# A change to a kernel

A Trainium2 kernel in raw Bass. Each change is traced through the code before it is run; then its result is given, and at the end why.

## The inputs

From the reference program:

~~~python
D_MODEL = 1024
BATCH = 1
SEQ = 512
DEPTH = 1
DEC_BATCH = 8
DEC_SEQ = 4
PAST_LEN = 4096
PAGE_SIZE = 128
MLA_HEADS = 8
QK_NOPE_DIM = 64
QK_ROPE_DIM = 32
V_HEAD_DIM = 64
Q_LORA_RANK = 384
KV_LORA_RANK = 256
KV_CACHE_DIM = KV_LORA_RANK + QK_ROPE_DIM
ROPE_THETA = 10000.0
MLA_SCALE = (QK_NOPE_DIM + QK_ROPE_DIM) ** -0.5
Q_BLOCK = 128
LRU_WIDTH = D_MODEL // 2
LRU_BLOCKS = 8
LRU_BLOCK_DIM = LRU_WIDTH // LRU_BLOCKS
LRU_C = 8.0
CONV_WIDTH = 4
MIX_OUT = MLA_HEADS * V_HEAD_DIM + LRU_WIDTH
IN_PROJ_DIM = Q_LORA_RANK + KV_LORA_RANK + QK_ROPE_DIM + 2 * LRU_WIDTH
IN_SPLITS = (Q_LORA_RANK, Q_LORA_RANK + KV_LORA_RANK, Q_LORA_RANK + KV_LORA_RANK + QK_ROPE_DIM,
             Q_LORA_RANK + KV_LORA_RANK + QK_ROPE_DIM + LRU_WIDTH)
N_MEM = 256
MEM_HEADS = 4
MEM_HEAD_DIM = D_MODEL // MEM_HEADS
D_FF = 4 * D_MODEL
EPS = 1e-6
F32 = jnp.float32
kernel_name = "hybrid_mla_rglru_memory_decode_step"
~~~

The reference program's inputs, by name, type and shape:

~~~text
x_prompt: float32 [1, 512, 1024]
x_sample: float32 [8, 4, 1024]
cache_mla: float32 [1, 320, 128, 288]
cache_mem_k: float32 [1, 8, 256, 4, 256]
cache_mem_v: float32 [1, 8, 256, 4, 256]
state_lru_h: float32 [1, 8, 512]
state_conv: float32 [1, 8, 3, 512]
page_table: int32 [8, 32]
mem_prompt: float32 [1, 256, 1024]
norm_mix_g: float32 [1, 1024]
w_in: float32 [1, 1024, 1696]
q_norm_g: float32 [1, 384]
w_q_up: float32 [1, 384, 768]
kv_norm_g: float32 [1, 256]
w_uk: float32 [1, 256, 8, 64]
w_uv: float32 [1, 256, 8, 64]
conv_w: float32 [1, 4, 512]
conv_b: float32 [1, 512]
lru_w_a: float32 [1, 8, 64, 64]
lru_b_a: float32 [1, 512]
lru_w_x: float32 [1, 8, 64, 64]
lru_b_x: float32 [1, 512]
lru_lambda: float32 [1, 512]
w_out: float32 [1, 1024, 1024]
norm_mem_g: float32 [1, 1024]
mem_norm_g: float32 [1, 1024]
w_mem_q: float32 [1, 1024, 1024]
w_mem_k: float32 [1, 1024, 1024]
w_mem_v: float32 [1, 1024, 1024]
w_mem_o: float32 [1, 1024, 1024]
norm_mlp_g: float32 [1, 1024]
w_up: float32 [1, 1024, 4096]
w_down: float32 [1, 4096, 1024]
final_norm_g: float32 [1024]
~~~

## The kernel

This version passes the check below. Parts that the changes do not touch are left out, as marked.

~~~python
import concourse.bass as bass
from concourse import mybir
from contextlib import ExitStack
F32 = mybir.dt.float32
F32R = mybir.dt.float32r
I32 = mybir.dt.int32
U32 = mybir.dt.uint32
ALU = mybir.AluOpType
ACT = mybir.ActivationFunctionType
AX = mybir.AxisListType.X
D, TP, BD, TD = 1024, 512, 8, 4
TS = BD * TD
T = TP + TS
# ... lines 14 to 16 left out
H, DN, DR, DV = 8, 64, 32, 64
QR, CR = 384, 256
ROW = CR + DR
# ... lines 20 to 27 left out
MEM_SCALE = float(MD ** -0.5)
A_N = 4 * H
NH = 2 * BD
# ... lines 31 to 59 left out
def build(nc, x_prompt, x_sample, cache_mla, cache_mem_k, cache_mem_v, state_lru_h, state_conv, page_table,
# ... lines 61 to 67 left out
    with ctx:
# ... lines 69 to 72 left out
        def at(name, shape, dt, offset):
            return nc.alloc_sbuf_tensor_at(name, shape, dt, offset=offset)
# ... lines 75 to 82 left out
        ident = keep("ident", [128, 128])
# ... lines 84 to 107 left out
        P0 = top[0]
# ... lines 109 to 118 left out
        pg = [at(f"pg{r}", [128, 16, ROW], F32, o) for r, o in enumerate((P0, W0, P0 + 18432, P0 + 36864))]
        M0 = P0 + 36864
# ... lines 121 to 140 left out
        q = at("q", [128, H, T], F32, Q0)
# ... lines 142 to 154 left out
        sqb = [at(f"sqb{j}", [128, 2, T], F32, o) for j, o in enumerate((M0 + 34816, M0 + 43520))]
        Kb = at("Kb", [128, 4, TP], F32, M0)
        vn = at("vn", [128, 4, 512], F32, M0 + 8192)
# ... lines 158 to 167 stand in the diff
        sn = at("sn", [128, 2, 2], F32, M0 + 37312)
        nmn = at("nmn", [128, 2], F32, M0 + 37344)
        pTs = at("pTs", [128, 512], F32, M0 + 37440)
# ... lines 171 to 177 stand in the diff
        ctxh = at("ctxh", [128, NH, CR], F32, Q0)
        pnT = at("pnT", [32, 256], F32, Q0 + 16384)
        ml = at("ml", [32, 2, 9, BD], F32, M0 + 18432)
        wt = at("wt", [32, 9, BD], F32, M0 + 19072)
        mx = at("mx", [32, BD], F32, M0 + 19456)
# ... lines 183 to 185 left out
        ctxa = at("ctxa", [128, 2, BD, 32], F32, M0 + 23808)
# ... lines 187 to 189 left out
        kv = [at(f"kv{i}", [128, 2, D], F32, o) for i, o in enumerate(
            [P0 + 8192 * i for i in range(4)] + [M0 + 16384 + 8192 * i for i in range(3)])]
        kv7 = [at(f"kv7{m}", [128, D], F32, o) for m, o in enumerate((P0 + 32768, R0))]
# ... lines 193 to 206 left out
        gps = ctx.enter_context(nc.psum_tensor("gps", [128, 4, 512], F32))
        aux = ctx.enter_context(nc.psum_tensor("aux", [128, 4, 512], F32))
# ... lines 209 to 217 left out
        pool_set = sem("pool_set")
# ... lines 219 to 222 left out
        nx_hi, nx_lo, nx_sq, nx_acc, nx_ps, nx_var, nx_rt = (
            sem(f"nx_{s}") for s in ("hi", "lo", "sq", "acc", "ps", "var", "rt"))
# ... lines 225 to 232 left out
        q_raw, q_swap, q_rope, q_ok = sem("q_raw"), sem("q_swap"), sem("q_rope"), sem("q_ok")
        row_T, row_ev, row_out = sem("row_T"), sem("row_ev"), [sem("row_out0"), sem("row_out1")]
        v_ok, k_rope, k_ok = sem("v_ok"), sem("k_rope"), sem("k_ok")
        at_s, at_nm, at_exp, at_p, at_T, at_pT, at_pv, at_hi, at_lo = (
            sem(f"at_{s}") for s in ("s", "nm", "exp", "p", "T", "pT", "pv", "hi", "lo"))
        wk_T, wk_ev, ql_ps, ql_ok = sem("wk_T"), sem("wk_ev"), sem("ql_ps"), sem("ql_ok")
        page_in = [sem(f"page_in{r}") for r in range(4)]
        g_rope = sem("g_rope")
        idx_ok = sem("idx_ok")
        new_pe, new_dve, new_act = sem("new_pe"), sem("new_dve"), sem("new_act")
        g_T, g_ta, g_td, g_S, g_max, g_exp, g_PT, g_pe, g_V, g_cb = (
            sem(f"g_{s}") for s in ("T", "ta", "td", "S", "max", "exp", "PT", "pe", "V", "cb"))
# ... lines 245 to 278 left out
        def _(sp):
            sp.dma_start(ident[:, :], t_ident).then_inc(ident_in, 16)
# ... lines 281 to 283 left out
            def load_unit(u, src, n):
# ... lines 285 to 287 left out
                sp.dma_start(wraw[:, u % 2, 0:n].rearrange("p (k n) -> p k n", k=k), src).then_inc(raw_in[u % 2], 16)
            for i in range(2):
                load_unit(i, win_v[:, :, IN_COLS[i]:IN_COLS[i] + 128], 1024)
            sp.wait_ge(pool_set, 2)
# ... lines 292 to 299 left out
            def load_tables(g):
                for t, src in ((cosT, t_cos), (sinT, t_sin), (swap, t_swap)):
                    sp.dma_start(t[32 * g:32 * g + 32, :], src).then_inc(const_in, 16)
# ... lines 303 to 305 left out
            for i in range(2, 14):
# ... lines 307 to 309 left out
                if i == 7:
                    for t, src in ((causal[:, :], t_causal), (newmask[:, :, :], t_new)):
                        sp.dma_start(t, src).then_inc(const_in, 16)
# ... lines 313 to 338 left out
            def place_rope(a):
                sp.wait_ge(q_rope, 2 * a + 2)
                for j in range(4):
                    sp.dma_start(q[64:96, 4 * a + j, :], qr[32 * j:32 * j + 32, a, :]).then_inc(q_ok, 16)
            def store_conv(first, end):
                for b in range(first, end):
                    sp.dma_start(conv_sample[0, b], tnat[16 + TD * b + 1:16 + TD * b + 4, :]).then_inc(y_out, 16)
# ... lines 346 to 355 left out
            sp.wait_ge(at_lo, 4)
            sp.dma_start(wuv[:, :, :], wuv_v).then_inc(side_in, 16)
            def load_kv(n):
                src = by_pairs(cache_mem_k[0, n] if n < 8 else cache_mem_v[0, n - 8])
                if n % 8 < 7:
                    sp.dma_start(kv[n % 8][:, :, :], src).then_inc(kv_in[n % 8], 16)
                else:
                    for m in range(2):
                        sp.dma_start(kv7[m][:, :], src[:, m, :]).then_inc(kv_in[7], 16)
            sp.wait_ge(g_V, NH - 2)
            for i in range(2):
                load_unit(U_OUT + i, wout_v[:, :, 128 * i:128 * i + 128], 1024)
            sp.wait_ge(g_V, NH)
# ... lines 369 to 401 left out
            sp.wait_ge(y_out, 16 * (1 + 3 + BD + 5))
        @block.gpsimd
        def _(pool):
            nc.gpsimd.memset(ones[:, :], 1.0).then_inc(pool_set, 1)
            nc.gpsimd.memset(lw[:, :, :, :], 0.0).then_inc(pool_set, 1)
            nc.gpsimd.iota(lane[:, :], [[0, 1]], channel_multiplier=1).then_inc(pool_set, 1)
# ... lines 408 to 416 left out
            def split_first():
                pool.wait_ge(raw_in[0], 16)
                for z in range(2):
                    part = slice(512 * z, 512 * z + 512)
# ... lines 421 to 425 left out
            def split_rest(u):
                slot = u % 2
                pool.wait_ge(raw_in[slot], 16 * (u // 2 + 1))
                for z in range(2):
                    part = slice(512 * z, 512 * z + 512)
                    pool.wait_ge(w_hi, 2 * (u - U_MK) + z + 1)
                    ins = nc.gpsimd.tensor_tensor(wlo[:, slot, part], wraw[:, slot, part],
                                                  whi[:, slot, part].bitcast(F32), ALU.subtract)
                    ins.then_inc((w_half, w_ready)[z], 1)
            def gather(n):
                nc.gpsimd.indirect_dma_start(
                    pg[n % 4][:, :, :].rearrange("p k d -> p (k d)"), None, rows_of_pages,
                    bass.IndirectOffsetOnAxis(ap=idx[:, n:n + 1], axis=0)).then_inc(page_in[n % 4], 16)
            for u in range(U_MLP + len(MLP)):
                n = 384 if U_QU <= u < U_UV else 1024
                if u == U_OUT:
                    pool.wait_ge(idx_ok, 1)
                    pool.wait_ge(nm_lo, 5)
                    pool.wait_ge(gl_lo, NW)
                    pool.wait_ge(tail_T, 1)
# ... lines 446 to 455 stand in the diff
                    for i in range(NH - 4):
                        pool.wait_ge(g_V, i + 1)
# ... lines 458 to 464 left out
                if u == 2:
                    pool.wait_ge(ident_in, 32)
                    pool.wait_ge(nx_var, 3)
                    for i in range(5):
                        w = 128 if i < 4 else TS
                        nc.gpsimd.tensor_scalar(dg[0:w, i, 0:w], ident[0:w, 0:w], rsx[0:w, i:i + 1], 1.0, ALU.mult,
                                                ALU.mult).then_inc(pool_set, 1)
# ... lines 472 to 476 left out
        def _(pe):
# ... lines 478 to 492 left out
            def act_tile(u, t, first=None, src=(act_hi, act_lo)):
# ... lines 494 to 498 left out
                product(lambda a: gps[:, 2 * (t % 2) + a, 0:HALF], KD,
                        lambda w, k: weights(u % 2, 128, w, k, 0, 128),
                        lambda x, k, part: src[x][:, k, part], T_PARTS, first).then_inc(tile_done, 1)
# ... lines 502 to 534 left out
            pe.wait_ge(pool_set, 1)
            nc.tensor.transpose(gps[:, 2, 0:8], vecrow[0:8, :], ident[0:8, 0:8]).then_inc(vec_T, 1)
# ... lines 537 to 553 left out
            def token_factors(k):
                if k == 1:
                    pe.wait_ge(pool_set, 8)
# ... lines 557 to 620 left out
            def mem_turn(n):
# ... lines 622 to 624 left out
                src = memKT[:, n, :]
# ... lines 626 to 649 left out
            def row_turn(i):
# ... lines 651 to 658 left out
                nc.tensor.transpose(aux[0:n, 3, CR:ROW], kr[64:96, 128 * i:128 * i + n],
                                    ident[64:96, 64:96]).then_inc(row_T, 1)
            pe.wait_ge(nm_lo, 5)
            pe.wait_ge(kr_ok, 1)
            for i in range(6):
# ... lines 664 to 666 left out
                product(lambda a: gps[:, 2 * (t % 2) + a, 0:HALF], 3,
                        lambda w, k: weights(u % 2, 128, w, k, 0, 128),
                        lambda x, k, part: (qn_hi, qn_lo)[x][:, k, part], T_PARTS).then_inc(tile_done, 1)
# ... lines 670 to 681 left out
            def k_pair(j):
# ... lines 683 to 685 left out
                product(lambda a: gps[:, 2 * (t % 2), 0:TP], 2,
                        lambda w, k: weights(U_UK % 2, 512, w, k, 128 * j, 128),
                        lambda x, k, part: (cn_hi, cn_lo)[x][:, k, 0:TP], (None,)).then_inc(tile_done, 1)
            T_BANK = (gps[:, 1, :], aux[:, 3, :])
            O_BANK = (gps[:, 3, :], gps[:, 0, :])
            W_BANK = gps[:, 2, :]
            def absorb_turn(g):
                if g >= 2:
                    pe.wait_ge(wk_ev, 2)
                for i in range(4):
                    h, c = 2 * g + i // 2, i % 2
                    o = 512 * c + 64 * h
                    mm = nc.tensor.transpose(gps[0:64, (1, 3, 2, 3)[g], 128 * i:128 * i + 128],
                                             wraw[:, U_UK % 2, o:o + 64], ident[:, :])
                mm.then_inc(wk_T, 1)
            def absorb():
                pe.wait_ge(wk_ev, 4)
                pe.wait_ge(tile_free[1], (T_UK + 3) // 2 + 1)
                for g in range(2):
                    for h in range(4):
                        mm = nc.tensor.matmul(W_BANK[32 * h:32 * h + 32, CR * g:CR * g + CR], q[0:64, 4 * g + h, TP:T],
                                              wukT[:, 4 * g + h, :], start=True, stop=True, skip_group_check=True)
                mm.then_inc(ql_ps, 1)
            def absorb_back():
                pe.wait_ge(ql_ok, 1)
                for c in range(2):
                    for g in range(2):
# ... lines 713 to 720 stand in the diff
                        nc.tensor.matmul(out, qlat[:, c, 4 * g:4 * g + 4, :].rearrange("p b q -> p (b q)"),
                                         cn[:, c, TP:T], start=(c == 0), stop=False)
# ... lines 723 to 727 left out
            pe.wait_ge(q_ok, 16 * H)
# ... lines 729 to 732 left out
            for n in range(4 * H + 5):
                if n < 4 * H:
# ... lines 735 to 745 left out
                    if n >= 3:
                        pe.wait_ge(at_exp, n - 2)
# ... lines 748 to 750 left out
                if 0 <= m < 4 * H:
                    pe.wait_ge(at_p, m + 1)
                    if m >= 2:
                        pe.wait_ge(at_pT, m - 1)
# ... lines 755 to 761 left out
                if m >= 0 and m % 2:
                    j, i = m // 8, ORDER[m % 8 // 2]
                    pe.wait_ge(at_pT, m + 1)
# ... lines 765 to 768 left out
                    if m % 8 == 1 and m >= 16:
                        pe.wait_ge(at_lo, j - 1)
                    for kt in range(i + 1):
                        for e in range(2):
                            h = 2 * j + e
                            mm = nc.tensor.matmul(O_BANK[j % 2][64 * e:64 * e + 64, 128 * i:128 * i + 128],
                                                  vn[:, kt, 64 * h:64 * h + 64], pT[:, e, kt, 128 * i:128 * i + 128],
                                                  start=(kt == 0), stop=(kt == i), skip_group_check=True)
                    mm.then_inc(at_pv, 1)
                if n == 18:
# ... lines 779 to 818 stand in the diff
                if n:
                    pe.wait_ge(g_pe, n)
                for i in range(4):
                    mm = nc.tensor.transpose(aux[:, 0, 128 * i:128 * i + 128], ps[n % 2][:, 128 * i:128 * i + 128],
                                             ident[:, :])
                mm.then_inc(g_PT, 1)
            def values(n):
                pe.wait_ge(g_pe, n + 1)
                if n >= 1:
                    pe.wait_ge(g_cb, n)
                for i in range(4):
                    for j in range(4):
                        mm = nc.tensor.matmul(aux[32 * j:32 * j + 32, 3, 0:256],
                                              pTs[:, 128 * i + 32 * j:128 * i + 32 * j + 32],
                                              pg[n % 4][:, 4 * j + i, 0:CR], start=(i == 0), stop=(i == 3),
                                              skip_group_check=True)
                mm.then_inc(g_V, 1)
            turn(0)
            for g in range(2):
                mm = nc.tensor.transpose(aux[0:32, 3, 128 * g:128 * g + 128], pn[:, g, :], ident[:, :])
            mm.then_inc(new_pe, 1)
            score(0)
            pe.wait_ge(new_dve, 2)
            for g in range(2):
                mm = nc.tensor.matmul(aux[:, 2, 256 * g:256 * g + 256], pnT[:, 128 * g:128 * g + 128], rows_s[:, 0:CR],
                                      start=True, stop=True)
            mm.then_inc(new_pe, 1)
            pe.wait_ge(new_dve, 3)
            for n in range(NH - 1):
                turn(n + 1)
                turn_p(n)
                score(n + 1)
                values(n)
            turn_p(NH - 1)
            for j in range(4):
                nc.tensor.matmul(aux[0:32, 1, 32 * j:32 * j + 32], ident[:, 32 * j:32 * j + 32],
                                 sl[:, :, :, :].rearrange("p m h b -> p (m h b)"), start=True, stop=True)
            for j in range(4):
                mm = nc.tensor.matmul(aux[0:32, 1, 128 + 4 * j:132 + 4 * j], ident[:, 32 * j:32 * j + 32],
                                      sn[:, :, :].rearrange("p m g -> p (m g)"), start=True, stop=True)
            mm.then_inc(fold_pe, 1)
            def out_part(i, a, ks):
# ... lines 861 to 863 left out
                                              (act_hi, act_lo)[x][:, k, T_PARTS[a]],
                                              start=(k == 4 and s == 0), stop=(k == 3 and s == 2))
# ... lines 866 to 872 stand in the diff
            pe.wait_ge(w_ready, U_OUT + 1)
            out_part(0, 0, (4, 5))
            values(NH - 1)
# ... lines 876 to 878 left out
            pe.wait_ge(g_cb, NH)
            for j in range(4):
                nc.tensor.matmul(aux[32 * j:32 * j + 32, 3, 0:16], ident[0:32, 0:32],
                                 wt[:, 2 * j:2 * j + 2, :].rearrange("p a b -> p (a b)"), start=True, stop=True)
            for j in range(4):
                mm = nc.tensor.matmul(aux[32 * j:32 * j + 32, 3, 16:18], ident[0:32, 0:32],
# ... lines 885 to 889 left out
            for g in range(2):
                for j in range(4):
                    for half in range(2):
                        b = 4 * g + j
                        mm = nc.tensor.matmul(aux[32 * j:32 * j + 32, 2 - g, 0:256], wd[:, 8 * half + b, :],
                                              ctxh[:, 2 * b + half, :], start=(half == 0), stop=(half == 1),
                                              skip_group_check=True)
# ... lines 897 to 941 left out
            def key_score(b):
# ... lines 943 to 946 left out
                for dd in range(2):
                    for h in range(MH):
                        mm = nc.tensor.matmul(aux[32 * h:32 * h + 32, 3, 0:M], zq[:, 2 * h + dd, 32 * b:32 * b + 32],
                                              kcT[:, (MH * b + h) % 8, 2 * dd:2 * dd + 2, :].rearrange("p a n -> p (a n)"),
                                              start=(b == 0 and dd == 0), stop=(b == BD - 1 and dd == 1),
                                              skip_group_check=True)
# ... lines 953 to 961 left out
            for n in range(4 * MH + 3):
                if n < 4 * MH:
                    h, i = divmod(n, 4)
                    if n >= 2:
                        pe.wait_ge(at_exp, A_N + n - 1)
# ... lines 967 to 976 left out
                if n == 4 * MH:
                    pe.wait_ge(at_exp, A_N + n - 1)
                    for b in range(BD):
                        pe.wait_ge(kv_in[b], 32 if b < 7 else 64)
                        for m in range(2):
                            for h in range(MH):
                                mm = nc.tensor.matmul(aux[32 * h:32 * h + 32, 0, 0:MD],
# ... lines 984 to 986 left out
                                                      skip_group_check=True)
                    mm.then_inc(ks_pv, 1)
                m = n - 2
                if 0 <= m < 4 * MH:
# ... lines 991 to 993 left out
                    if m >= 2:
                        pe.wait_ge(at_pT, A_N + m - 1)
# ... lines 996 to 999 left out
                if n == 4 * MH + 2:
                    pe.wait_ge(ks_o, 1)
                    pe.wait_ge(at_exp, A_N + 4 * MH)
# ... lines 1003 to 1007 left out
                if m >= 0 and m % 4 == 3:
                    h = m // 4
                    pe.wait_ge(at_pT, A_N + m + 1)
                    for dd in range(2):
                        o = 2 * h + dd
                        if o >= 4:
                            pe.wait_ge(at_lo, 4 + o - 3)
# ... lines 1015 to 1019 left out
            for i in range(8):
                act_tile(U_MO + i, T_MO + i, (lambda k: pe.wait_ge(at_lo, 4 + k + 1)) if i == 0 else None)
# ... lines 1022 to 1060 left out
        def _(act):
            count = [0]
            def step(ins):
                count[0] += 1
                ins.then_inc(act_step, 1)
                act.wait_ge(act_step, count[0])
# ... lines 1067 to 1135 left out
            for k in range(KD):
                nc.scalar.activation(mT_hi[:, k, :], aux[:, k // 2, (k % 2) * 256:(k % 2) * 256 + 256], ACT.Copy,
                                     scale=cols("mem_norm_g", k)).then_inc(mn_hi, 1)
            def weight_hi(n, z):
# ... lines 1140 to 1148 left out
                part = slice(512 * z, 512 * z + 512)
                nc.scalar.copy(whi[:, u % 2, part], wraw[:, u % 2, part]).then_inc(w_hi, 1)
            def mem_copy(n):
                t = T_MK + n
                act.wait_ge(tile_done, t + 1)
                nc.scalar.copy(memKT[:, n, :], gps[:, 2 * (t % 2), 0:M]).then_inc(tile_free[t % 2], 1)
# ... lines 1155 to 1174 left out
            def lru_exp(w):
# ... lines 1176 to 1178 left out
                for m, (fn, s) in enumerate(((ACT.Exp, -1.0), (ACT.Tanh, 0.5))):
                    b = nba[:, NW * m + w:NW * m + w + 1]
                    nc.scalar.activation(ge[w][:, m, 0:TP], aux[:, m, :], fn, bias=b, scale=s).then_inc(lg_e, 1)
# ... lines 1182 to 1185 left out
            def lru_decay(w):
# ... lines 1187 to 1189 left out
                nc.scalar.activation(lra[:, w, :], ge[w][:, 0, :], ACT.Exp, scale=spl[:, 0, w:w + 1]).then_inc(lg_a, 1)
                nc.scalar.activation(lt[:, 2, :], ge[w][:, 0, :], ACT.Tanh, scale=spl[:, 1, w:w + 1]).then_inc(lg_a, 1)
# ... lines 1192 to 1205 left out
            for w in range(NW):
                act.wait_ge(lg_v, w + 1)
                nc.scalar.activation(lrv[:, w, :], lrv[:, w, :], ACT.Sqrt, scale=0.25).then_inc(lg_s, 1)
# ... lines 1209 to 1214 left out
            def gelu_tanh(w):
                act.wait_ge(gl_z, w + 1)
                nc.scalar.activation(lt[:, w, :], lt[:, w, :], ACT.Tanh, scale=0.5).then_inc(gl_e, 1)
            def gelu_hi(w):
                act.wait_ge(gl_t, w + 1)
                nc.scalar.copy(act_hi[:, 4 + w, :], lt[:, w, :]).then_inc(gl_hi, 1)
# ... lines 1221 to 1256 left out
            nc.scalar.copy(tnat[:, :], aux[0:48, 2, :]).then_inc(tail_ev, 1)
            def row_copy(i):
# ... lines 1259 to 1265 left out
                dst = rowp[:, i % 2, :] if i < 4 else rows_s[:, :]
                nc.scalar.copy(dst, aux[0:n, 3, 0:ROW]).then_inc(row_ev, 1)
                act.wait_ge(row_ev, i + 1)
                if i < 4:
                    act.dma_start(rows_prompt[0, 0, 128 * i:128 * i + 128, :], dst).then_inc(row_out[i % 2], 16)
                else:
                    act.dma_start(rows_sample[0].rearrange("b t n -> (b t) n"), dst).then_inc(row_out[0], 16)
# ... lines 1273 to 1287 left out
            act.wait_ge(y_out, 16 * (1 + 3 + BD))
            act.wait_ge(q_ok, 16 * H)
# ... lines 1290 to 1295 left out
            def k_copy(j):
# ... lines 1297 to 1300 left out
                nc.scalar.copy(Kb[0:64, (2 * j) % 4, :], gps[0:64, 2 * (t % 2), :]).then_inc(k_ok, 1)
                nc.scalar.copy(Kb[0:64, (2 * j + 1) % 4, :], gps[64:128, 2 * (t % 2), :]).then_inc(k_ok, 1)
# ... lines 1303 to 1307 left out
            for n in range(4 * H + 7):
                if n < 4 * H:
# ... lines 1310 to 1315 left out
                    nc.scalar.activation(pb[n % 4][:, 0:w], aux[:, n % 3, 0:w], ACT.Exp, bias=sm[:, 0, n:n + 1],
                                         scale=1.0, accum_out=sm[:, 1, n:n + 1]).then_inc(at_exp, 1)
                m = n - 3
                if 0 <= m < 4 * H:
# ... lines 1320 to 1323 left out
                    nc.scalar.copy(pT[:, m % 2, 0:i + 1, 128 * i:128 * i + 128],
                                   T_BANK[m % 2][:, 0:128 * (i + 1)].rearrange("p (k n) -> p k n", n=128)
                                   ).then_inc(at_pT, 1)
                m = n - 7
                if m >= 0 and m % 8 == 7:
# ... lines 1329 to 1344 stand in the diff
            turned(0)
            act.wait_ge(row_out[0], 48)
            act.wait_ge(row_out[1], 32)
            for n in range(NH):
                act.wait_ge(g_max, n + 1)
                if n >= 2:
                    act.wait_ge(g_PT, n - 1)
                nc.scalar.activation(ps[n % 2][:, :], aux[:, 1 + n % 2, :], ACT.Exp, bias=nm[:, n:n + 1],
                                     scale=1.0, accum_out=sl[:, 1, n % 2, n // 2:n // 2 + 1]).then_inc(g_exp, 1)
                if n >= 1:
                    keep_ctx(n - 1)
                if n < NH - 1:
                    turned(n + 1)
            act.wait_ge(fold_dve, 1)
            nc.scalar.activation(wt[:, :, :], wt[:, :, :], ACT.Exp).then_inc(fold_act, 1)
            keep_ctx(NH - 1)
            act.wait_ge(so_ps, 1)
            nc.scalar.copy(act_hi[:, 0:4, TP:T], aux[:, 3, 0:4 * TS].rearrange("p (k n) -> p k n", k=4)
# ... lines 1363 to 1371 left out
            nc.scalar.activation(sst[:, 2:3], ident[:, 0:1], ACT.Exp)
            for n in range(0, BD * MH, 2):
# ... lines 1374 to 1376 left out
                nc.scalar.copy(kcT[:, n % 8, :, :], gps[:, n % 4, :].rearrange("p (a n) -> p a n", a=4)
                               ).then_inc(ks_ea, 1)
            act.wait_ge(ks_max, 1)
            nc.scalar.activation(sps[:, :], aux[:, 3, 0:M], ACT.Exp, bias=sst[:, 1:2], scale=MEM_SCALE,
                                 accum_out=sst[:, 2:3]).then_inc(ks_exp, 1)
            for n in range(4 * MH + 3):
                if n < 4 * MH:
# ... lines 1384 to 1386 left out
                    nc.scalar.activation(mp[:, n % 2, :], aux[:, n % 2, 0:M], ACT.Exp, bias=msm[:, 0, n:n + 1],
                                         scale=MEM_SCALE, accum_out=msm[:, 1, n:n + 1]).then_inc(at_exp, 1)
                m = n - 2
                if 0 <= m < 4 * MH:
                    h, i = divmod(m, 4)
                    act.wait_ge(at_T, A_N + m + 1)
                    if i == 0 and h >= 2:
                        act.wait_ge(at_pv, 2 * H + 2 * (h - 1))
                    nc.scalar.copy(mpT[:, h % 2, :, 128 * i:128 * i + 128],
                                   aux[:, 2 + m % 2, 0:M].rearrange("p (k n) -> p k n", n=128)).then_inc(at_pT, 1)
# ... lines 1397 to 1401 left out
                if m >= 0 and m % 4 == 3:
                    for o in (2 * (m // 4), 2 * (m // 4) + 1):
                        act.wait_ge(at_pv, 2 * H + o + 1)
                        nc.scalar.copy(act_hi[:, o, 0:TP], gps[:, o % 4, :]).then_inc(at_hi, 1)
                if n == 4 * MH:
                    act.wait_ge(ks_pv, 1)
                    nc.scalar.copy(sctx[:, :], aux[:, 0, 0:MD]).then_inc(ks_o, 1)
            raw_norm(2, "norm_mlp_g")
            for i, (kind, g, j) in enumerate(MLP):
                if kind == "up":
# ... lines 1412 to 1419 left out
                    nc.scalar.copy(hidden(n)[0], ms[:, n % 2, :]).then_inc(mlp_hi, 1)
# ... lines 1421 to 1437 left out
        def _(dve):
            count = [0]
            loop = [0]
            def step(ins):
                count[0] += 1
                ins.then_inc(dve_step, 1)
                dve.wait_ge(dve_step, loop[0] + count[0])
# ... lines 1445 to 1579 left out
            dve.wait_ge(pool_set, 3)
# ... lines 1581 to 1603 left out
            R = slice(64, 96)
# ... lines 1605 to 1610 left out
            V.tensor_tensor(kr[R, :], kr[R, :], lt[R, 3, :], ALU.add).then_inc(kr_ok, 1)
# ... lines 1612 to 1649 left out
                V.tensor_tensor(qr[:, a, :], qr[:, a, :], ntq[:, :], ALU.add).then_inc(q_rope, 1)
                dve.wait_ge(q_rope, 2 * a + 2)
            dve.wait_ge(gl_lo, NW)
# ... lines 1653 to 1671 stand in the diff
                    V.tensor_copy(qrc[0:32, :].rearrange("p (b q) -> p b q", b=BD), newmask[:, :, :])
# ... lines 1673 to 1692 stand in the diff
                              gps[0:64, (1, 3, 2, 3)[g], :].rearrange("p (h n) -> p h n", h=2)).then_inc(wk_ev, 1)
            turned_uk(0)
            turned_uk(1)
            for n in range(4 * H + 8):
                if n < 4 * H:
# ... lines 1698 to 1701 left out
                    V.tensor_reduce(sm[:, 0, n:n + 1], aux[:, n % 3, 0:w], AX, ALU.max, negate=True).then_inc(at_nm, 1)
                m = n - 1
                if 0 <= m < 4 * H:
                    w = 128 * (ORDER[m % 8 // 2] + 1)
                    dve.wait_ge(at_exp, m + 1)
                    step(V.reciprocal(sm[:, 1, m:m + 1], sm[:, 1, m:m + 1]))
                    V.tensor_scalar(pb[m % 4][:, 0:w], pb[m % 4][:, 0:w], sm[:, 1, m:m + 1], None, ALU.mult
                                    ).then_inc(at_p, 1)
# ... lines 1710 to 1716 stand in the diff
                    j = m // 8
                    dve.wait_ge(at_hi, j + 1)
# ... lines 1719 to 1728 stand in the diff
            dve.wait_ge(at_pv, 2 * H)
            rope_turned(0)
            turned(0)
            dve.wait_ge(new_pe, 2)
            V.tensor_copy(pnT[:, :], aux[0:32, 3, 0:256]).then_inc(new_dve, 1)
            dve.wait_ge(new_pe, 3)
            V.tensor_copy(ctxn[:, :], aux[:, 2, :]).then_inc(new_dve, 1)
            for n in range(NH):
                dve.wait_ge(g_S, n + 1)
                step(V.tensor_reduce(sl[:, 0, n % 2, n // 2:n // 2 + 1], aux[:, 1 + n % 2, :], AX, ALU.max))
                V.tensor_scalar(nm[:, n:n + 1], sl[:, 0, n % 2, n // 2:n // 2 + 1], -1.0, None, ALU.mult
                                ).then_inc(g_max, 1)
                if n < NH - 1:
                    rope_turned(n + 1)
                    turned(n + 1)
# ... lines 1744 to 1752 left out
            step(V.tensor_reduce(mx[:, :], ml[:, 0, :, :].rearrange("p a b -> p b a"), AX, ALU.max))
            V.tensor_tensor(wt[:, :, :], ml[:, 0, :, :], mx[:, :].unsqueeze(1).to_broadcast([32, 9, BD]), ALU.subtract
# ... lines 1755 to 1757 left out
            step(V.tensor_reduce(mx[:, :], ml[:, 0, :, :].rearrange("p a b -> p b a"), AX, ALU.add))
            step(V.reciprocal(mx[:, :], mx[:, :]))
            V.tensor_tensor(wt[:, :, :], wt[:, :, :], mx[:, :].unsqueeze(1).to_broadcast([32, 9, BD]), ALU.mult
# ... lines 1761 to 1803 left out
            V.tensor_copy(zq[:, :, :].rearrange("p o (b x) -> p o b x", b=BD)[:, :, :, 0:TD],
                          qm[:, :, TP:T].rearrange("p o (b t) -> p o b t", b=BD)).then_inc(ks_q, 1)
# ... lines 1806 to 1811 left out
            dve.wait_ge(ks_S, BD)
# ... lines 1813 to 1818 left out
            V.tensor_copy(zq[:, :, :].rearrange("p o (b x) -> p o b x", b=BD)[:, :, :, 0:TD],
                          aux[:, 2, 0:256].rearrange("p (o b t) -> p o b t", o=8, b=BD)).then_inc(ks_z, 1)
            for n in range(4 * MH + 3):
# ... lines 1822 to 1827 left out
                if 0 <= m < 4 * MH:
                    dve.wait_ge(at_exp, A_N + m + 1)
# ... lines 1830 to 1839 left out
                if m >= 0 and m % 4 == 3:
                    for o in (2 * (m // 4), 2 * (m // 4) + 1):
                        dve.wait_ge(at_hi, 4 + o + 1)
                        V.tensor_tensor(act_lo[:, o, 0:TP], gps[:, o % 4, :], act_hi[:, o, 0:TP].bitcast(F32),
                                        ALU.subtract).then_inc(at_lo, 1)
# ... lines 1845 to 1918 left out
~~~

## The check

Each version is built for the chip and then run in the instruction-level simulator with its race detector on. The run must end, and the outputs must be finite and agree with the reference within bounds. A version can fail by a data race, a semaphore race, a deadlock, NaN or inf, wrong values, a read of memory that it has not written, or a refusal by the build. The simulator fills memory that was never written with NaN and refuses most reads of bytes that still belong to an earlier tile.

## Change 1, to the kernel above

~~~diff
--- before.py
+++ after.py
@@ -158,10 +158,12 @@
         pb = [at(f"pb{i}", [128, 512], F32, o) for i, o in enumerate((M0 + 16384, M0 + 18432, COS0, COS0 + 2048))]
         pT = at("pT", [128, 2, 4, 512], F32, M0 + 20480)
         sm = at("sm", [128, 3, 32], F32, M0 + 36864)
-        cT = at("cT", [128, 2, 2048], F32, M0 + 18432)
+        cT = at("cT", [128, 2048], F32, M0 + 18432)
+        cB = at("cB", [128, 16, 128], F32, M0 + 26624)
         ropT = at("ropT", [128, 16, 32], F32, M0 + 34816)
         wukT = at("wukT", [64, H, CR], F32, P0 + 18432)
         qln = at("qln", [128, 2, CR], F32, P0 + 28672)
+        qlr = at("qlr", [128, 2, 4, 4, 32], F32, P0 + 30720)
         pn = at("pn", [128, 2, 32], F32, R0 + 3456)
         sl = at("sl", [128, 2, 2, BD], F32, M0 + 37120)
         nm = at("nm", [128, 16], F32, M0 + 37248)
@@ -171,7 +173,8 @@
         qrc = at("qrc", [128, BD * 32], F32, M0 + 50112)
         ctxn = at("ctxn", [128, 512], F32, M0 + 41792)
         qlat = at("qlat", [128, 2, BD, 32], F32, M0 + 43968)
-        qropez = at("qropez", [128, BD, 128], F32, M0 + 46016)
+        qB = at("qB", [128, BD, 4, 32], F32, M0 + 46016)
+        qrope4 = at("qrope4", [128, BD, 32], F32, M0 + 39936)
         ps = [at("ps0", [128, 512], F32, M0 + 50112), at("ps1", [128, 512], F32, R0)]
         pick = at("pick", [128, 32], F32, M0 + 52160)
         wuv = at("wuv", [128, 2, 512], F32, COS0)
@@ -446,10 +449,9 @@
                     pool.wait_ge(tile_done, T_QU)
                     gather(0)
                     pool.wait_ge(tile_done, T_OUT)
-                    nc.gpsimd.memset(qropez[:, :, :], 0.0).then_inc(pool_set, 1)
                     pool.wait_ge(wk_T, 4)
                     gather(1)
-                    pool.wait_ge(ql_ps, 2)
+                    pool.wait_ge(ql_ps, 4)
                     gather(2)
                     pool.wait_ge(at_lo, 4)
                     gather(3)
@@ -713,8 +715,16 @@
                         o = 256 * c + 128 * g
                         mm = nc.tensor.transpose(W_BANK[:, o:o + 128], qln[:, g, 128 * c:128 * c + 128], ident[:, :])
                 mm.then_inc(ql_ps, 1)
+            def block_back(p):
+                pe.wait_ge(ql_ok, 2 + p)
+                for x in range(2):
+                    for g in range(2):
+                        o = 256 * x + 128 * g
+                        mm = nc.tensor.transpose(W_BANK[:, o:o + 128],
+                                                 qlr[:, g, 2 * p + x, :, :].rearrange("p r d -> p (r d)"), ident[:, :])
+                mm.then_inc(ql_ps, 1)
             def new_rows():
-                pe.wait_ge(ql_ok, 2)
+                pe.wait_ge(ql_ok, 4)
                 for g in range(2):
                     out = W_BANK[:, 32 * g:32 * g + 32]
                     for c in range(2):
@@ -779,40 +789,42 @@
                     absorb()
                 if n == 22:
                     absorb_back()
-                if n == 28:
+                if n in (25, 28):
+                    block_back((n - 25) // 3)
+                if n == 30:
                     new_rows()
             def turn(n):
                 pe.wait_ge(page_in[n % 4], 16 * (n // 4) + 16)
-                for i in range(8):
-                    k = 8 * n + i
+                for i in range(4):
+                    k = 4 * n + i
                     if k >= 4:
-                        pe.wait_ge((g_ta, g_td)[k % 2], (k - 4) // 2 + 1)
+                        pe.wait_ge(g_ta, k - 3)
                     else:
                         pe.wait_ge((at_pT, new_act, at_lo, at_lo)[k], (4 * H, 2, 3, 4)[k])
                     for z in range(4):
-                        c, j = divmod(i, 4)
                         mm = nc.tensor.transpose(gps[:, (k + 1) % 4, 128 * z:128 * z + 128],
-                                                 pg[n % 4][:, 4 * j + z, 128 * c:128 * c + 128], ident[:, :])
+                                                 pg[n % 4][:, 4 * i + z, 0:128], ident[:, :])
                     mm.then_inc(g_T, 1)
             def score(n):
                 b = n // 2
                 out = aux[:, 1 + n % 2, :]
+                by_group = lambda j: out[32 * j:32 * j + 32, :].rearrange("p (i g k) -> p g i k", i=4, g=4)
                 if n >= 2:
                     pe.wait_ge(g_exp, n - 1)
-                for c in range(2):
-                    for j in range(4):
-                        k = 8 * n + 4 * c + j
-                        pe.wait_ge((g_ta, g_td)[k % 2], k // 2 + 1)
-                        nc.tensor.matmul(out[32 * j:32 * j + 32, :], qlat[:, c, b, :],
-                                         cT[:, c, 512 * j:512 * j + 512], start=(c == 0), stop=False,
-                                         skip_group_check=True)
+                for j in range(4):
+                    pe.wait_ge(g_ta, 4 * n + j + 1)
+                    nc.tensor.matmul(out[32 * j:32 * j + 32, :], qlat[:, 0, b, :], cT[:, 512 * j:512 * j + 512],
+                                     start=True, stop=False, skip_group_check=True)
                 pe.wait_ge(g_rope, n + 1)
-                for g in range(4):
-                    for j in range(4):
-                        mm = nc.tensor.matmul(
-                            out[32 * j:32 * j + 32, :].rearrange("p (i g k) -> p g i k", i=4, g=4)[:, g, :, :],
-                            qropez[:, b, 32 * g:32 * g + 32], ropT[:, 4 * j:4 * j + 4, :], start=False, stop=(g == 3),
-                            skip_group_check=True)
+                pe.wait_ge(g_td, 4 * n + 4)
+                for x in range(5):
+                    for g in range(4):
+                        rows = slice(32 * g, 32 * g + 32)
+                        for j in range(4):
+                            q_x, k_x = ((qB[rows, b, x, :], cB[rows, 4 * j:4 * j + 4, 32 * x:32 * x + 32]) if x < 4
+                                        else (qrope4[rows, b, :], ropT[rows, 4 * j:4 * j + 4, :]))
+                            mm = nc.tensor.matmul(by_group(j)[:, g, :, :], q_x, k_x, start=False, stop=(x == 4 and g == 3),
+                                                  skip_group_check=True)
                 mm.then_inc(g_S, 1)
             def turn_p(n):
                 pe.wait_ge(g_exp, n + 1)
@@ -866,7 +878,6 @@
                 return mm
             pe.wait_ge(gl_lo, NW)
             pe.wait_ge(at_lo, 4)
-            pe.wait_ge(g_td, 4 * NH)
             pe.wait_ge(g_ta, 4 * NH)
             pe.wait_ge(tile_free[0], T_OUT // 2)
             pe.wait_ge(tile_free[1], T_OUT // 2)
@@ -1329,16 +1340,15 @@
                     j = m // 8
                     act.wait_ge(at_pv, 4 * j + 4)
                     nc.scalar.copy(act_hi[:, j, 0:TP], gps[:, 3 - 3 * (j % 2), :]).then_inc(at_hi, 1)
-                if n == 31:
+                if n == 32:
                     act.wait_ge(new_dve, 1)
                     for g in range(2):
                         nc.scalar.activation(pn[:, g, :], gps[:, 2, 32 * g:32 * g + 32], ACT.Exp, bias=nmn[:, g:g + 1],
                                              scale=1.0, accum_out=sn[:, 1, g:g + 1]).then_inc(new_act, 1)
             def turned(n):
-                for k in range(8 * n, 8 * n + 8, 2):
+                for k in range(4 * n, 4 * n + 4):
                     act.wait_ge(g_T, k + 1)
-                    i = k % 8
-                    nc.scalar.copy(cT[:, i // 4, 512 * (i % 4):512 * (i % 4) + 512], gps[:, (k + 1) % 4, :]).then_inc(g_ta, 1)
+                    nc.scalar.copy(cT[:, 512 * (k % 4):512 * (k % 4) + 512], gps[:, (k + 1) % 4, :]).then_inc(g_ta, 1)
             def keep_ctx(n):
                 act.wait_ge(g_V, n + 1)
                 nc.scalar.copy(ctxh[:, n, :], aux[:, 3, 0:256]).then_inc(g_cb, 1)
@@ -1653,19 +1663,34 @@
             dve.wait_ge(tail_T, 1)
             for s in range(4):
                 V.tensor_copy(Kb[R, s, :], kr[R, 0:TP]).then_inc(k_rope, 1)
+            def spread(r):
+                src = gps[:, 2, :].rearrange("p (g c) -> p g c", g=2)[:, :, 128:256]
+                return V.tensor_copy(qlr[:, :, :, r, :], src.rearrange("p g (x d) -> p g x d", x=4))
+            def by_head(dst, x):
+                return V.tensor_copy(dst.rearrange("p b (h t) -> p h b t", t=TD),
+                                     gps[:, 2, x * 256:x * 256 + 256].rearrange("p (h b t) -> p h b t", h=H, t=TD))
             def absorbed(n):
                 if n == 18:
                     dve.wait_ge(tile_done, T_UK + 4)
-                    dve.wait_ge(pool_set, 9)
+                    dve.wait_ge(q_ok, 16 * H)
+                elif n == 19:
+                    dve.wait_ge(ql_ps, 1)
+                    V.tensor_copy(qln[:, :, :], gps[:, 2, :].rearrange("p (g c) -> p g c", g=2))
+                    spread(0)
                 elif n == 20:
-                    dve.wait_ge(ql_ps, 1)
-                    V.tensor_copy(qln[:, :, :], gps[:, 2, :].rearrange("p (g c) -> p g c", g=2)).then_inc(ql_ok, 1)
-                elif n in (19, 21, 22, 23):
-                    if n == 19:
-                        dve.wait_ge(q_ok, 16 * H)
-                    r = 32 * (0, 0, 1, 2, 3)[n - 19]
-                    step(V.tensor_copy(qropez[r:r + 32, :, r:r + 32].rearrange("p b (h t) -> p h b t", t=TD),
-                                       q[R, :, TP:T].rearrange("p h (b t) -> p h b t", t=TD)))
+                    spread(1)
+                    spread(2)
+                elif n == 21:
+                    spread(3).then_inc(ql_ok, 1)
+                elif n == 23:
+                    dve.wait_ge(ql_ps, 2)
+                    by_head(qlat[:, 0, :, :], 0)
+                    by_head(qlat[:, 1, :, :], 1).then_inc(ql_ok, 1)
+                elif n in (26, 29):
+                    p = (n - 26) // 3
+                    dve.wait_ge(ql_ps, 3 + p)
+                    by_head(qB[:, :, 2 * p, :], 0)
+                    by_head(qB[:, :, 2 * p + 1, :], 1).then_inc(ql_ok, 1)
                 elif n == 24:
                     V.memset(qrc[32:64, :], 0.0)
                     V.memset(kr[32:64, TP:T], 0.0)
@@ -1673,20 +1698,16 @@
                     V.tensor_copy(kr[0:32, TP:T], ident[0:32, 0:32])
                     step(V.tensor_copy(qrc[R, :].rearrange("p (b h t) -> p h b t", b=BD, t=TD),
                                        q[R, :, TP:T].rearrange("p h (b t) -> p h b t", t=TD)))
-                elif n == 26:
+                elif n == 27:
                     step(V.tensor_reduce(pick[:, :], ident[:, :].rearrange("p (j q) -> p q j", j=4), AX, ALU.add))
-                elif n == 25:
-                    dve.wait_ge(ql_ps, 2)
-                    for c in range(2):
-                        ins = V.tensor_copy(qlat[:, c, :, :].rearrange("p b (h t) -> p h b t", t=TD),
-                                            gps[:, 2, c * 256:c * 256 + 256].rearrange("p (h b t) -> p h b t", h=H, t=TD))
-                        if c == 0:
-                            step(ins)
-                    ins.then_inc(ql_ok, 1)
-                elif n == 30:
+                elif n == 31:
                     dve.wait_ge(new_pe, 1)
                     step(V.tensor_reduce(sn[:, 0, :], gps[:, 2, 0:64].rearrange("p (g k) -> p g k", g=2), AX, ALU.max))
                     V.tensor_scalar(nmn[:, :], sn[:, 0, :], -1.0, None, ALU.mult).then_inc(new_dve, 1)
+                elif n in (33, 34):
+                    for r in (64 * (n - 33), 64 * (n - 33) + 32):
+                        V.tensor_copy(qrope4[r:r + 32, :, :].rearrange("p b (h t) -> p h b t", t=TD),
+                                      q[R, :, TP:T].rearrange("p h (b t) -> p h b t", t=TD))
             def turned_uk(g):
                 dve.wait_ge(wk_T, g + 1)
                 V.tensor_copy(wukT[:, 2 * g:2 * g + 2, :],
@@ -1710,7 +1731,7 @@
                 if n == 2:
                     turned_uk(2)
                     turned_uk(3)
-                if 18 <= n <= 32:
+                if 18 <= n <= 34:
                     absorbed(n)
                 m = n - 8
                 if m >= 0 and m % 8 == 7:
@@ -1719,10 +1740,8 @@
                     V.tensor_tensor(act_lo[:, j, 0:TP], gps[:, 3 - 3 * (j % 2), :], act_hi[:, j, 0:TP].bitcast(F32),
                                     ALU.subtract).then_inc(at_lo, 1)
             def turned(n):
-                for k in range(8 * n + 1, 8 * n + 8, 2):
-                    dve.wait_ge(g_T, k + 1)
-                    i = k % 8
-                    V.tensor_copy(cT[:, i // 4, 512 * (i % 4):512 * (i % 4) + 512], gps[:, (k + 1) % 4, :]).then_inc(g_td, 1)
+                for j in range(0, 16, 4):
+                    V.transpose(cB[:, j:j + 4, :], pg[n % 4][:, j:j + 4, 128:256]).then_inc(g_td, 1)
             def rope_turned(n):
                 dve.wait_ge(page_in[n % 4], 16 * (n // 4) + 16)
                 V.transpose(ropT[:, :, :], pg[n % 4][:, :, CR:ROW]).then_inc(g_rope, 1)
~~~

### Trace

1. Inventory.
- Addresses: cT becomes [128,2048]; new cB takes the upper half of old cT; new qlr at P0+30720; qB replaces qropez; new qrope4 at M0+39936.
- Pool: the qropez memset and its `pool_set` increment go; `gather(2)` waits `ql_ps` 4.
- PE: `block_back(p)` at n=25 and 28; `new_rows` at n=30 waits `ql_ok` 4; `turn` has 4 transposed groups; `score` has 4 full matmuls plus 80 of K=32; the closing `g_td` wait goes.
- ACT: the pn exponentials move to n=32; `turned` does all four copies, `g_ta`.
- DVE: `absorbed` is rescheduled over 18..34; `turned` becomes four 32x32-block transposes of page columns 128:256, `g_td`.

2. Bytes. cT is M0+18432..26624, cB is 16*128*4=8192, so M0+26624..34816, and ropT starts there. qln ends at P0+30720; qlr is 2*4*4*32*4=4096, ending P0+34816, inside pg[2] (P0+18432..36864). qB is 4096 at M0+46016..50112, exactly up to qrc. qrope4 is 1024, M0+39936..40960; pTs ends at M0+39488 and ctxn starts at M0+41792, so the printed neighbours leave it room. Unprinted allocations in that hole cannot be excluded. rowp and rows_s would need 2304+1152=3456 bytes, which equals the R0 offset of pn, so R0 is a plausible home for them. Another tenant: sqb1 ends at M0+47872 and belongs to norms long after n=26.

3. W_BANK chain (gps bank 2), by value. PE n=18 `absorb` gives ql_ps=1. DVE n=19 waits 1, copies qln and spread(0); n=20 spreads 1 and 2; n=21 spread 3 gives ql_ok=1. PE n=22 waits 1 and transposes over the bank, ql_ps=2. DVE n=23 waits 2, fills qlat, ql_ok=2. PE n=25 waits 2, ql_ps=3; DVE n=26 gives ql_ok=3; PE n=28 waits 3, ql_ps=4; DVE n=29 gives ql_ok=4; PE n=30 waits 4. `new_rows` gives new_pe=1, read by DVE n=31, new_dve=1, ACT n=32, new_act=2. Each overwrite follows the last read. Only bank 2 is involved; O_BANK uses 3 and 0, T_BANK 1 and aux 3.

4. Can the chain lock? PE n=22 needs DVE n=21, whose reduction needs scores issued at PE n=21 and whose normalisation needs exp 20. PE n=25 needs DVE n=23, whose `ql_ok` is issued before its `at_hi` wait. PE n=30 needs DVE n=29. ACT n=32 needs DVE n=31, which needs PE n=30 and score 31. Every wait points to a same or earlier iteration and no cycle forms. ACT runs to n=38, so n=32 is reached; DVE's range `18 <= n <= 34` includes 33 and 34.

5. Dropped `step` on the first qlat copy: is qlat[:,0] complete when ql_ok=2? The second `by_head` carries the increment. The VectorE queue is strict FIFO, and the Trainium skill's VectorE page warns that same-engine read-after-write is not safe. No DVE instruction reads these buffers back: qlat, qlr and qB are read by PE behind a later DVE increment. The n=24 memsets already rely on the same arrangement, with one stepped copy at the end.

6. Values. qln has partition 32h+token and column 256g+latent. `spread(r)` puts latent 128+32x+d in qlr[:,g,x,r,d]. `block_back(p)` transposes [128,(r d)] into row 32r+d, column 256x'+128g+32h+tok, so `by_head(qB[:,:,2p+x',:],x')` gives qB[32r+d,b,x,(h t)], replicated for every r. The DVE transpose gives cB[32g+d,page row j,32x+k]=pg[32g+k,j,128+32x+d]. A K=32 product over rows 32g lands in `by_group(j)[:, g, :, :]`, columns 128i+32g+k, which is key 32g+k of row 4j+i. cT gives column 128z+key of row 4j+z: the same layout. x=4 with qrope4 and ropT equals the old rope term without its zeros. Latent 0..127 plus 4*32 plus 32 makes all 288.

7. PSUM flags: each j starts once over all 512 columns of its quadrant with start=True, then every small matmul accumulates onto set bits. The four starts are in different quadrants, so none clears another.

8. Row tiles: lhsT and rhs both start at 32g, output at 32j, all legal positions. Matmuls of different g write the same bank aux 1+n%2, with j repeating after four issues. The Trainium skill's PSUM page warns that two TensorE writes from different row tiles into one bank and quadrant raise a collision when they overlap. On silicon (g=0,j=0) and (g=1,j=0) are separated only by issue order. TensorE matmuls start and complete in program order, and they touch disjoint columns across g, so no numeric hazard arises. Whether the simulator's detector treats same-engine writes as a conflict is not shown; this stays open as the largest risk.

9. Transposed groups. n=0: k=0..3 write banks 1,2,3,0 behind at_pT 32, new_act 2, at_lo 3 and 4. k=4 (n=1) waits g_ta 1, the copy of k=0 from bank 1. k=63 waits 60. Total g_ta is 64=4*NH, matching the wait before `out_part`; DVE no longer reads these banks, so the dropped `g_td` wait there guards nothing.

10. Reuse of cT and cB. ACT `turned(n+1)` follows `g_max` n+1, behind g_S n+1. DVE `turned(n+1)` follows its g_S n+1 wait. g_S is on the last matmul of score(n). First write of cB lies over pT (M0+20480..36864): `dve.wait_ge(at_pv, 2 * H)`, 16 of 16, closes it.

11. Page data: DVE `turned(n)` has no page wait of its own, but `rope_turned(n)` runs first with `page_in`, at n=0 and in the loop. Refill: g_V n+1 follows score(n), which waited g_td 4n+4 and g_rope n+1, so DVE's reads precede the gather. pg[2] over qlr: ql_ps=4 is the last read of qlr.

12. q reads at n=33,34: ctxh over q is first written after g_V 1, which needs DVE `turned(0)`, later in DVE order. pnT is a later DVE write on partitions 0..31, while the reads are 64..95. q itself is awaited by `q_ok` at n=18. qrope4 is ordered to PE by g_rope 1. kv6 (M0+32768..40960) covers qrope4, but also pTs, sn and nm; its exact wait is left out.

13. `pool_set`: three early plus five dg makes 8, which `token_factors` awaits; the printed wait for 9 is removed with its producer.

14. Weighing: no printed line yields a fault. The riskiest new access is DVE's cB write over pT and over the previous turn's cB, closed by `at_pv, 2 * H` and `g_S, n + 1`. The remaining doubts are the row-tile writes into one bank and the unprinted tenants around qrope4 and qlr. The forecast is a pass.

Verdict before the run: it passes the check (chance of passing: 77 in 100).

### Result

The version failed with a data race.

~~~text
PsumBankConflict: PSUM bank conflict (core 0): PE WRITE(aux) and the earlier PE WRITE(aux) both use PSUM bank 5, partitions 0-31, and nothing orders them: the earlier instruction is PE instruction #1606 and engine PE is only synchronized with PE instructions through #1599. PSUM collision: two Tensor Engine matmuls from different row tiles (stationary operands at SBUF partitions 0 and 32, tiling mode 32x32) write the same PSUM bank quadrant (partitions 0-31 and 0-31) without ordering. The PE array runs different row tiles of one tiling mode concurrently; on trn2 this is NRT error 1004 (PSUM_COLLISION) at 4 or more fp32 columns per matmul and silently wrong sums at 1-2 columns.
Prior Instruction I-3222 :  PE Matmult wait:S[g_td]>=4 out=[dt.float32@aux_set+512:[[2048, 32], [128, 4], [1, 32]]] in=[dt.float32@cB_126_set:[[2048, 32], [128, 4], [1, 32]], dt.float32@qB_140_set:[[1024, 32], [1, 32]]] start_tensor_calc=False stop_tensor_calc=False tile_size=(32, 32) tile_position=(0, 0) 
Current Instruction I-3226 :  PE Matmult out=[dt.float32@aux_set+544:[[2048, 32], [128, 4], [1, 32]]] in=[dt.float32@cB_126_set+65536:[[2048, 32], [128, 4], [1, 32]], dt.float32@qB_140_set+32768:[[1024, 32], [1, 32]]] start_tensor_calc=False stop_tensor_calc=False tile_size=(32, 32) tile_position=(32, 0) 
~~~

## Trying a fix

Step 8 found this pair. I-3222 is `x=0, g=0, j=0`; I-3226 is `x=0, g=1, j=0`: row tiles 0 and 32, bank 5, partitions 0-31. Queue order is insufficient. Each row tile must complete before the next; `g` outside `x` leaves three changes, and `ql_ps`, finished at 4, can count them.

~~~diff
--- before.py
+++ after.py
@@ -818,7 +818,9 @@
                 pe.wait_ge(g_rope, n + 1)
                 pe.wait_ge(g_td, 4 * n + 4)
-                for x in range(5):
-                    for g in range(4):
-                        rows = slice(32 * g, 32 * g + 32)
+                for g in range(4):
+                    rows = slice(32 * g, 32 * g + 32)
+                    if g:
+                        pe.wait_ge(ql_ps, 4 + 3 * n + g)
+                    for x in range(5):
                         for j in range(4):
                             q_x, k_x = ((qB[rows, b, x, :], cB[rows, 4 * j:4 * j + 4, 32 * x:32 * x + 32]) if x < 4
@@ -826,4 +828,6 @@
                             mm = nc.tensor.matmul(by_group(j)[:, g, :, :], q_x, k_x, start=False, stop=(x == 4 and g == 3),
                                                   skip_group_check=True)
+                    if g < 3:
+                        mm.then_inc(ql_ps, 1)
                 mm.then_inc(g_S, 1)
             def turn_p(n):
~~~

Each wait counts the preceding row tile's last matmul. `ql_ps` continues from 4, adds three per score and ends at 52. Its added increments are ordered after those that the older waits count: `new_rows` already waits `ql_ok` 4, behind `ql_ps` 4. `g_S` keeps its count and no semaphore is added. A left-out use of `ql_ps` or a fault later than the first score remains possible, but a pass is likelier. Chance of passing: 81 in 100.

The patched version passed the check.

The pass confirms that ordering the row tiles removes the fault and that extending `ql_ps` to 52 is accepted, though the patched version was not run on a chip. This is a cure, and the K=32 products stay. Given up is overlap between row tiles, three times per score. "Each row tile must complete before the next" is true only within one bank and quadrant: separate banks would also serve.

## Why change 1 failed

The deciding rule is in the message and in the Trainium skill's PSUM page: different row tiles of one tiling mode may not write one bank and quadrant unsynchronised, even at other columns. The starting kernel multiplied all 128 rows of the zero-padded `qropez[:, b, 32 * g:32 * g + 32]`, so it had no separate row tiles here.

A chip would be harmed: each matmul writes 128 columns, and the page measured error 1004 from four upward.

The trace in hindsight. Step 8 found the right place and closed it wrongly. It named the page's warning about row tiles, then answered that matmuls "start and complete in program order, and they touch disjoint columns across g, so no numeric hazard arises". Completion in order does not stop two row tiles from running at the same time, and the same PSUM page says a different address in the same bank and quadrant still collides. The TensorE page likewise describes matmuls in different row groups as concurrent, starting about 4 ns apart.

The step also left the verdict to what the detector might do, though the page gives the hazard as the chip's own. Step 14 then demoted it below the cB write and said "no printed line yields a fault". The recounted bytes, semaphore values and layout in steps 2, 3, 6 and 9 hold, and the patched version passes with them unchanged.

To carry over. When a padded K=128 matmul is split into K=32 products at operand partitions 0, 32, 64 and 96, check that different row tiles never write the same PSUM bank and 32-partition quadrant without a semaphore wait or an explicit drain between them; issue order and disjoint columns do not make it safe.
